# A change to a kernel

A Trainium2 kernel in raw Bass. Each change is traced through the code before it is run; then its result is given, and at the end why.

## The inputs

From the reference program:

~~~python
D_MODEL = 1024
BATCH = 1
SEQ = 256
DEPTH = 2
GRID_W = 64
CTX_LEN = 256
EPS = 1e-6
ROPE_THETA = 10000.0
Q_BLOCK = 128
FOURIER_WIDTH = D_MODEL // 4
FOURIER_GROUPS = 4
FOURIER_GROUP_DIM = FOURIER_WIDTH // FOURIER_GROUPS
DIFF_WIDTH = D_MODEL - FOURIER_WIDTH
DIFF_HEAD_DIM = 64
DIFF_V_DIM = 2 * DIFF_HEAD_DIM
DIFF_HEADS = DIFF_WIDTH // DIFF_V_DIM
IN_WIDTH_EVEN = 3 * DIFF_WIDTH + FOURIER_WIDTH
ATTN_SCALE = DIFF_HEAD_DIM ** -0.5
LAMBDA_STD = 0.1
CONV_WIDTH = 31
D_FF = -(-8 * D_MODEL // (3 * 256)) * 256
N_A_LAYERS = DEPTH // 2
N_B_LAYERS = DEPTH - N_A_LAYERS
D_RNN = D_MODEL
RG_HEADS = 4
RG_BLOCK = D_RNN // RG_HEADS
CONV_W = 4
RG_C = 8.0
HEAD_DIM = 128
N_HEADS = D_MODEL // HEAD_DIM
D_ATT = N_HEADS * HEAD_DIM
MOBA_BLOCK = 256
MOBA_TOPK = 3
Q_CHUNK = 16
NEG_INF = -1e30
_drawn_inputs = setup_inputs
def setup_inputs(seed=0):
    out = dict(first_inputs(seed))
    for name, value in second_inputs(seed + 1).items():
        if name != "x":
            out[name + "_2"] = value
    return out
def setup_inputs(seed=0):
    import zlib
    import numpy as np
    out = dict(_drawn_inputs(seed))
    spreads = {}
    factors = {'ev_lambda_q2': 8.0,
     'od_pw1_b': 8.0,
     'od_dw_b': 6.042,
     'od_ln_g': 3.55,
     'od_ln_b': 7.726,
     'od_pw2_b': 5.187,
     'norm_g_2': 5.685,
     'rg_conv_b_2': 7.574,
     'rg_b_a_2': 8.0,
     'rg_b_x_2': 8.0,
     'kv_norm_g_2': 8.0,
     'kv_mod_b_2': 8.0,
     'final_norm_g_2': 2.795}
    for name, (base, spread) in spreads.items():
        noise = np.random.default_rng([zlib.crc32(name.encode()), seed]).standard_normal(out[name].shape)
        drawn = base * np.exp(spread * noise) if base else spread * noise
        out[name] = jnp.asarray(drawn.astype(out[name].dtype))
    for name, factor in factors.items():
        out[name] = (out[name] * factor).astype(out[name].dtype)
    return out
~~~

## The kernel

This version passes the check below. Parts that the changes do not touch are left out, as marked.

~~~python
from contextlib import ExitStack
import concourse.bass as bass
from concourse import mybir
F32 = mybir.dt.float32
R32 = mybir.dt.float32r
BF16 = mybir.dt.bfloat16
ALU = mybir.AluOpType
ACT = mybir.ActivationFunctionType
AX_X = mybir.AxisListType.X
P = 128
D = 1024
KT = D // P
S = 256
NT = S // P
EPS = 1e-6
D_FF = 2816
DIFF_W = 768
HEADS = DIFF_W // P
# ... lines 19 to 59 left out
WHOLE = {"ss": NT, "ms": 1, "rstd": 1, "xn": NT, "tr": 2 * KT, "full": KT, "hi": KT, "lo": KT}
SPLIT = {"full": KT, "hi": KT, "lo": KT}
TILED = {"ss": 2 * NT, "ms": NT, "rstd": NT, "xn": NT, "tr": NT * KT, "full": NT * KT, "hi": NT * KT, "lo": NT * KT}
RESCALED = {"ss": 2 * NT, "ms": NT, "rstd": NT, "xn": NT}
GATED = {"diag": 1, "gmm": 1, "gate": 2}
PRODUCT = {**GATED, "part": 2}
STEPS = [("n_x", WHOLE), ("n_ctx", WHOLE),
         ("sub", {"ss": 12, "ms": 1, "rstd": 1, "xn": NT, "tr": 2 * HEADS, "full": HEADS, "hi": HEADS, "lo": HEADS}),
# ... lines 68 to 70 left out
         ("n_rg", {**TILED, "ss": NT}), ("rg", SPLIT), ("rg_out", PRODUCT), ("n_kv", TILED), ("n_att", {"tr": 2 * KT, **SPLIT}),
         ("ao", {"tr": 2 * KT, "hi": KT, "lo": KT}), ("att_out", PRODUCT), ("n_last", RESCALED), ("last", GATED)]
# ... lines 73 to 76 left out
        STEPS_BEFORE[_kind, _stage] = _seen.get(_kind, 0)
        _seen[_kind] = _seen.get(_kind, 0) + _count
ADDS = dict(STEPS)
AFTER_DENSE = ((4, 5), (2, 3))
AFTER_FFN = ((2, 4), (3, 5))
# ... lines 82 to 87 stand in the diff
    with ExitStack() as ctx:
        sems = {}
        def sem(name):
            if name not in sems:
                sems[name] = ctx.enter_context(nc.semaphore(name))
            return sems[name]
        def seen(kind, stage, n):
            return sem(kind), STEPS_BEFORE[kind, stage] + n
        ARENA = 16512
        def place(name, shape, offset, dtype=F32):
            return nc.alloc_sbuf_tensor_at(name, shape, dtype, offset=ARENA + offset)
        KB = 1024
# ... lines 100 to 104 left out
        BIG = 116 * KB
        xT_hi = place("xT_hi", [P, KT, S], 164 * KB, R32)
        xT_lo = place("xT_lo", [P, KT, S], 172 * KB, R32)
        x = place("x", [P, NT, D], 180 * KB)
        S1 = 188 * KB
        xn = place("xn", [P, NT, D], S1)
# ... lines 111 to 121 left out
        ident = small("ident", [P, P])
# ... lines 123 to 132 left out
        ss = small("ss", [P, 12])
# ... lines 134 to 140 left out
        rsum = small("rsum", [P, 2, 2])
# ... lines 142 to 151 left out
        ctxT_hi = place("ctxT_hi", [P, KT, S], BIG + 32 * KB, R32)
        ctxT_lo = place("ctxT_lo", [P, KT, S], BIG + 40 * KB, R32)
        qT = place("qT", [P, HEADS, S], BIG)
        kT = place("kT", [P, HEADS, KEYS], BIG + 6 * KB)
        v_tok = place("v_tok", [P, 4, DIFF_W], BIG + 18 * KB)
        f_tok = place("f_tok", [P, NT, S], BIG + 30 * KB)
        rope_cos = place("rope_cos", [P, 512], 196 * KB)
        rope_sin = place("rope_sin", [P, 512], 198 * KB)
        rot = place("rot", [P, 2, 512], S1)
        k_ctx = place("k_ctx", [P, 2, 512], S1 + 4 * KB)
        prob = place("prob", [P, 2, 2, 512], BIG + 32 * KB)
        diff = place("diff", [P, 2, 512], BIG + 40 * KB)
        diffT = place("diffT", [P, 2, 4, P], BIG + 44 * KB)
# ... lines 165 to 171 stand in the diff
        silu_g = place("silu_g", [P, NT, 256], BIG)
        hid = place("hid", [P, NT, 256], BIG + 2 * KB)
        hT_hi = place("hT_hi", [P, 2, S], BIG + 4 * KB, R32)
        hT_lo = place("hT_lo", [P, 2, S], BIG + 6 * KB, R32)
        zeros = place("zeros", [P, 512], BIG + 8 * KB, BF16)
# ... lines 177 to 208 left out
        bank = [ctx.enter_context(nc.psum_tensor(f"bank{i}", [P, 512], F32)) for i in range(8)]
# ... lines 210 to 212 left out
        s_hi, s_lo, s_used = sem("w_hi"), sem("w_lo"), sem("w_used")
        s_step, s_red, s_cols = sem("job_step"), sem("job_reduced"), sem("job_cols")
# ... lines 215 to 304 left out
        def _(pool):
# ... lines 306 to 331 left out
                    pool.wait_ge(sem("rot"), 16)
# ... lines 333 to 335 left out
            pool.wait_ge(sem("rot"), 16)
# ... lines 337 to 354 left out
            for n in range(2 * NT):
                t, cols = n // 2, slice(512 * (n % 2), 512 * (n % 2) + 512)
                pool.tensor_tensor(x[:, t, cols], x[:, t, cols], bias_gate[:, cols], ALU.add).then_inc(sem("x_bias"), 1)
# ... lines 358 to 387 left out
        def _(act):
            def split_hi(u, i=None):
                if u >= UNITS:
                    return
                n = u + ADA0
                act.wait_ge(landed[n % N_LAND], at(32 * (n // N_LAND + 1), i, 32))
                if u >= N_SPLIT:
                    act.wait_ge(s_used, at(u - N_SPLIT + 1, i, 6))
                act.activation(w_hi[u % N_SPLIT][:, :], w_land[n % N_LAND][:, :], ACT.Copy).then_inc(s_hi, 1)
            def norm_square(stage, src, junk):
                for t in range(NT):
                    act.activation(junk[:, t, :], src[:, t, :], ACT.Square,
                                   accum_out=ss[:, t:t + 1]).then_inc(sem("ss"), 1)
            def half_squares(stage, residual_steps, ns=range(2 * NT), tiles_first=False):
                for n in ns:
                    t, c = (n // 2, n % 2) if tiles_first else (n % 2, n // 2)
                    act.wait_ge(sem("xres"), residual_steps + n + 1)
                    if n >= 2:
                        act.wait_ge(*seen("ss", stage, n - 1))
                    act.activation(sq_half[:, n % 2, :], x[:, t, 512 * c:512 * c + 512], ACT.Square,
                                   accum_out=ss[:, 2 * t + c:2 * t + c + 1]).then_inc(sem("ss"), 1)
            def full_hi(stage, full, hi, ks=range(KT)):
                for n, k in enumerate(ks):
                    act.wait_ge(*seen("full", stage, n + 1))
                    act.activation(hi[:, k, :], full[:, k, :], ACT.Copy).then_inc(sem("hi"), 1)
            def tile_hi(stage, full, hi, unit, residual_steps=None):
                for n in range(NT * KT):
# ... lines 415 to 420 left out
                    act.activation(hi[:, k, t * P:t * P + P], full[:, k, t * P:t * P + P], ACT.Copy).then_inc(sem("hi"), 1)
            def gate_copy(stage, dst=None, b=4):
                dst = gate if dst is None else dst
                act.wait_ge(*seen("gmm", stage, 1))
                for h in range(2):
                    act.activation(dst[:, 512 * h:512 * h + 512], bank[b + h][:, :], ACT.Copy).then_inc(sem("gate"), 1)
# ... lines 427 to 450 left out
            act.dma_start(ident[:, :], t_in["k_ident"]).then_inc(sem("ident_in"), 16)
# ... lines 452 to 462 left out
            norm_square("n_x", x, xn)
# ... lines 464 to 471 left out
            act.activation(ada_rows[:, 0, :], bank[0][:, :], ACT.Copy).then_inc(sem("ada0_rows"), 1)
            act.wait_ge(sem("ada0_used"), ADA0)
            act.activation(ada_rows[:, 1, :], bank[1][:, :], ACT.Copy).then_inc(sem("ada0_rows"), 1)
            split_hi(0)
            split_hi(1)
            full_hi("n_x", xfull, xT_hi)
            turned = [0]
            def turn_copy(dst, h0, nh, tok):
                n = turned[0]
# ... lines 481 to 487 stand in the diff
                    for t in range(NT):
                        turn_copy(qT, 4 * c, 4 - 2 * c, t * P)
                if c in (2, 3):
                    for src in range(2):
                        for t in range(NT):
                            turn_copy(kT, 4 * (c - 2), 4 - 2 * (c - 2), (S if src == 0 else 0) + t * P)
            for c in range(5):
                if c == 2:
# ... lines 496 to 498 left out
                    act.activation(sp_c[:, 1, :], sp_c[:, 0, :], ACT.Exp, scale=-1.0).then_inc(sem("sp_exp"), 1)
                split_hi(2 * c + 2)
# ... lines 501 to 504 left out
                if c == 1:
                    act.wait_ge(sem("four_gmm"), 1)
                    act.activation(four_g[:, :, :, :].rearrange("p c f n -> p (c f n)"), bank[2][:, :], ACT.Copy).then_inc(sem("four_gs"), 1)
                    full_hi("n_ctx", ctx_full, ctxT_hi)
                if c < 2:
                    split_hi(2 * c + 3)
                if c == 1:
# ... lines 512 to 518 stand in the diff
                    for t in range(NT):
                        act.activation(k_ctx[:, t, :], bank[2 + t][:, :], ACT.Copy).then_inc(sem("in_act"), 1)
                if c == 3:
                    act.wait_ge(s_used, 8)
                    act.wait_ge(sem("turn"), 8)
# ... lines 524 to 537 stand in the diff
                    act.wait_ge(sem("d_nb"), n + 1)
                    if n >= 2:
                        act.wait_ge(sem("d_diff"), n - 1)
                    act.activation(prob[:, n % 2, c, :], bank[2 * (n % 2) + c][:, :], ACT.Exp, scale=0.125,
                                   bias=nb[:, n % 2, c:c + 1], accum_out=esum[:, n % 2, c:c + 1]).then_inc(sem("d_exp"), 1)
# ... lines 543 to 565 stand in the diff
                gate_copy(stage)
                if stage == "pw2":
                    gate_copy("pw2b", bias_gate, 6)
                if stage == "att_out":
                    gate_copy("last", last_gate, 6)
                split_hi(BASE[stage] + 4)
                half_squares(after, residual_steps, (0, 1, 2))
                split_hi(BASE[stage] + 5)
# ... lines 574 to 576 left out
            def ffn(layer, loops):
                base = BASE[f"ffn{layer}"]
                off = layer * FCH
                tile_hi(f"n_ffn{layer}", xfull, xT_hi, base + 2, 8 * layer)
                def silu(c, u, i=None):
                    act.wait_ge(s_used, at(u + 2, i, 6))
                    for t in range(NT):
                        act.activation(silu_g[:, t, :], bank[t][:, 0:256], ACT.Silu).then_inc(sem("silu_g"), 1)
                def hidden_hi(c, i=None):
                    act.wait_ge(sem("h_turn"), at(off + c + 1, i, 2))
                    act.activation(hT_hi[:, :, :].rearrange("p k s -> p (k s)"), bank[6][:, :], ACT.Copy).then_inc(sem("hT_hi"), 1)
# ... lines 588 to 610 left out
            def rows_out(stage, dst, chunks):
                for c in chunks:
# ... lines 613 to 615 left out
                    act.wait_ge(s_used, BASE[stage] + 2 * c + 2)
                    if c >= 1:
                        act.wait_ge(sem(f"{stage}_turn"), c)
                    for t in range(NT):
                        act.activation(dst[:, t, :], bank[2 * (c % 2) + t][:, :], ACT.Copy).then_inc(sem(f"{stage}_tok"), 1)
                    yield c
            tile_hi("n_pw1", xfull, xT_hi, BASE["pw1"] + 2, 4)
            for c in rows_out("pw1", ag_tok, range(4)):
# ... lines 624 to 631 left out
                for e in range(2):
                    for n in range(PE_TAPS):
                        w = COL["od_dw_w_a"] + (CONV - PE_TAPS + n) * KT + 2 * c + e
                        act.activation(tap_diag[e][:, n, :], ident[:, :], ACT.Copy, scale=pcol[:, w:w + 1]).then_inc(sem("tap_diag"), 1)
            for k in range(KT):
                act.wait_ge(sem("ln_xc"), k + 1)
                act.activation(csq[:, k, :], conv[:, k, :], ACT.Square).then_inc(sem("ln_sq"), 1)
            for k in range(KT):
# ... lines 640 to 643 left out
                act.activation(xT_hi[:, k, :], xfull[:, k, :], ACT.Copy).then_inc(sem("hi"), 1)
            dense_out("pw2", "n_ffn1", 8)
            ffn(1, (3, 2))
            act.wait_ge(*seen("ss", "n_final", 2 * NT))
            for t in range(NT):
                act.wait_ge(sem("x_final"), t + 1)
                if t == 1:
                    act.wait_ge(*seen("ss", "n_rg", 1))
                act.activation(sq_half[:, :, :].rearrange("p c n -> p (c n)"), x[:, t, :], ACT.Square,
                               accum_out=ss[:, t:t + 1]).then_inc(sem("ss"), 1)
            tile_hi("n_rg", xfull, xT_hi, BASE["rg_in"] + 2)
            base = BASE["rg_in"]
            def rg_rows(c):
                act.wait_ge(s_used, base + 2 * c + 2)
                if c >= 1:
                    act.wait_ge(sem("rg_in_turn"), c)
                for t in range(NT):
                    act.activation(rg_tok[:, t, :], bank[2 * (c % 2) + t][:, :], ACT.Copy).then_inc(sem("rg_in_tok"), 1)
# ... lines 662 to 667 left out
            def rg_sigmoids(g):
# ... lines 669 to 675 left out
                if n == 0:
                    act.wait_ge(sem("rg_conv"), RG_CONV * 4 * (h // 2 + 1))
                    for k in (2 * h, 2 * h + 1):
                        act.wait_ge(sem("rg_sig"), rg_sigs(0, k))
                        act.activation(b_seq[:, k, :], r_gate[:, k, :], ACT.Tanh, scale=sp_c[:, 7, k:k + 1]).then_inc(sem("rg_th"), 1)
# ... lines 681 to 782 left out
                act.activation(xT_hi[:, k, :], bank[4 + k // 2][:, 256 * (k % 2):256 * (k % 2) + 256], ACT.Copy).then_inc(sem("hi"), 1)
# ... lines 784 to 786 left out
        def _(dve):
# ... lines 788 to 792 left out
            def split_lo(u, i=None):
                if u >= UNITS:
                    return
                n = u + ADA0
                dve.wait_ge(s_hi, at(u + 1, i, 6))
                dve.tensor_tensor(w_lo[u % N_SPLIT][:, :], w_land[n % N_LAND][:, :],
                                  w_hi[u % N_SPLIT][:, :].bitcast(F32), ALU.subtract).then_inc(s_lo, 1)
            def job_units(q, units, i=None):
                c = 0 if JOBS[q] < V_MOD0 else 2
                for j in units:
                    dve.wait_ge(a_landed[j % 2], at(16 * (2 * q + j // 2 + 1), i, 32))
                    for e in range(2):
                        n = 2 * j + e
                        w = a_land[j % 2][:, e * D:e * D + D]
                        if n == 0:
                            if q >= 1:
                                dve.wait_ge(s_red, at(q, i, 1))
                            ins = dve.tensor_scalar(job_sum[:, :], w, silu_c[:, c, n:n + 1], None, ALU.mult)
                        else:
                            dve.wait_ge(s_step, at(8 * q + n, i, 8))
                            ins = dve.scalar_tensor_tensor(out=job_sum[:, :], in0=w, scalar=silu_c[:, c, n:n + 1],
                                                           in1=job_sum[:, :], op0=ALU.mult, op1=ALU.add)
                        ins.then_inc(s_step, 1)
            def job_cols(q, i=None):
                v = JOBS[q]
                dve.wait_ge(s_red, at(q + 1, i, 1))
                if i is None:
                    dst, bias = mcol[:, v * KT:v * KT + KT], pcol[:, v * KT + (32 if v >= V_MOD0 else 0):][:, 0:KT]
                else:
                    dst = mcol[:, bass.ds(i * KT + v * KT, KT)]
                    bias = pcol[:, bass.ds(i * KT + (v * KT + (32 if v >= V_MOD0 else 0)), KT)]
                dve.tensor_tensor(dst, COLS[:, 0:KT], bias, ALU.add).then_inc(s_cols, 1)
# ... lines 825 to 830 left out
                        dve.tensor_scalar(dst[:, t, :], src[:, t, :], rstd[:, t:t + 1], None, ALU.mult).then_inc(sem("xn"), 1)
# ... lines 832 to 839 left out
                                      ALU.subtract).then_inc(sem("lo"), 1)
# ... lines 841 to 874 left out
                dve.tensor_scalar(xn[:, t, :], x[:, t, :], rstd[:, t:t + 1], None, ALU.mult).then_inc(sem("xn"), 1)
            def tile_operand(stage, full, hi, lo, shift, banks, between, unit, squares=2 * NT):
                def low(n):
# ... lines 878 to 880 left out
                    dve.tensor_tensor(lo[:, k, cols], full[:, k, cols], hi[:, k, cols].bitcast(F32),
                                      ALU.subtract).then_inc(sem("lo"), 1)
                for n in range(NT * KT):
# ... lines 884 to 893 left out
                    if n % 4 == 0:
                        dve.wait_ge(*seen("tr", stage, n + 4))
                    dve.tensor_scalar(full[:, k, t * P:t * P + P], bank[banks[t][k // 4]][:, P * (k % 4):P * (k % 4) + P],
                                      a_col[:, k:k + 1], mc(shift, k, 1), ALU.mult, ALU.add).then_inc(sem("full"), 1)
# ... lines 898 to 906 left out
            dve.tensor_tensor(ada_sel[:, :].rearrange("p (h c) -> p h c", h=2), by_group[:, 0, :, 0:2], by_group[:, 1, :, 0:2],
                              ALU.add).then_inc(sem("ada_sel"), 1)
# ... lines 909 to 915 left out
            for n, dst in enumerate((mcol[:, 0:2 * KT], mcol_ctx[:, :])):
                dve.tensor_tensor(dst.rearrange("p (v h b) -> p v h b", v=2, h=2), turned[:, :, :, :, n], bias0,
                                  ALU.add).then_inc(sem("ada0_cols"), 1)
# ... lines 919 to 925 left out
            def lambda_dots():
# ... lines 927 to 929 left out
                for n in range(2):
                    dve.tensor_tensor_reduce(lam_junk[:, n, :], lam_in[:, 2 * n, :], lam_in[:, 2 * n + 1, :], 1.0, 0.0,
                                             ALU.mult, ALU.add, lam_tmp[:, n:n + 1]).then_inc(sem("lam_dot"), 1)
# ... lines 933 to 935 left out
                dve.scalar_tensor_tensor(out=sp_c[:, 0, :], in0=sp_c[:, 2, :], scalar=2.0, in1=lam,
                                         op0=ALU.mult, op1=ALU.add).then_inc(sem("sp_abs"), 1)
            def softplus_lambda():
                dve.wait_ge(sem("lam_exp"), 1)
                link(dve.tensor_tensor(lam_tmp[:, 4:5], lam_tmp[:, 3:4], lam_tmp[:, 2:3], ALU.subtract))
                link(dve.tensor_scalar(lam_tmp[:, 5:6], lam_tmp[:, 4:5], -(1.0 - SUB_SCALE), None, ALU.add))
                dve.wait_ge(sem("sp_exp"), 1)
                link(dve.tensor_scalar(sp_c[:, 3, :], sp_c[:, 1, :], 2.0, None, ALU.add))
                link(dve.reciprocal(sp_c[:, 4, :], sp_c[:, 3, :]))
                link(dve.tensor_tensor(sp_c[:, 3, :], sp_c[:, 1, :], sp_c[:, 4, :], ALU.mult))
                link(dve.tensor_tensor(sp_c[:, 4, :], sp_c[:, 3, :], sp_c[:, 3, :], ALU.mult))
                link(dve.tensor_scalar(sp_c[:, 5, :], sp_c[:, 4, :], 1.0 / 17, 1.0 / 15, ALU.mult, ALU.add))
                for n in range(13, 0, -2):
                    link(dve.tensor_tensor(sp_c[:, 5, :], sp_c[:, 5, :], sp_c[:, 4, :], ALU.mult))
                    link(dve.tensor_scalar(sp_c[:, 5, :], sp_c[:, 5, :], 1.0 / n, None, ALU.add))
                link(dve.tensor_tensor(sp_c[:, 5, :], sp_c[:, 5, :], sp_c[:, 3, :], ALU.mult))
                link(dve.scalar_tensor_tensor(out=sp_c[:, 5, :], in0=sp_c[:, 5, :], scalar=2.0, in1=sp_c[:, 2, :],
                                              op0=ALU.mult, op1=ALU.add))
                dve.tensor_scalar(sp_c[:, 7, :], sp_c[:, 5, :], -RG_C, None, ALU.mult).then_inc(sem("sp_done"), 1)
            ITS = [(h, t) for h in range(HEADS) for t in range(NT)]
            def row_max(n):
                b = n % 2
                if n >= 2:
                    dve.wait_ge(sem("d_exp"), 2 * (n - 1))
                for c in range(2):
                    dve.wait_ge(sem("d_s"), 2 * n + c + 1)
                    dve.reduce_max(mx[:, b, c:c + 1], bank[2 * b + c][:, :], AX_X).then_inc(sem("d_mx"), 1)
                dve.wait_ge(sem("d_mx"), 2 * n + 2)
                dve.tensor_scalar(nb[:, b, :], mx[:, b, :], -0.125, None, ALU.mult).then_inc(sem("d_nb"), 1)
            dve.wait_ge(sem("rope_in"), 16)
            def rotate(src, t, n):
# ... lines 967 to 976 left out
                dve.tensor_tensor(o4[:, :, 0, :], c4[:, :, 0, :], s4[:, :, 1, :], ALU.subtract).then_inc(sem("rot"), 1)
                dve.tensor_tensor(o4[:, :, 1, :], s4[:, :, 0, :], c4[:, :, 1, :], ALU.add).then_inc(sem("rot"), 1)
            plan = [((s_used, 2), 0, 512, 0), ((s_used, 4), 2, 256, 2), ((sem("in_lat"), 1), 0, 512, 4),
                    ((sem("in_lat"), 2), 0, 256, 8)]
            def take(c):
# ... lines 982 to 985 left out
                for t in range(NT):
                    if c or t:
                        dve.wait_ge(sem("rot"), 4 * c + 2 * t)
                    rotate(bank[b + t], t, n)
                    if c == 1:
                        dve.tensor_copy(f_tok[:, t, :], bank[b + t][:, 256:512]).then_inc(sem("f_tok"), 1)
                    if c == 3:
                        dve.tensor_copy(v_tok[:, NT + t, 0:256], bank[b + t][:, 256:512]).then_inc(sem("v_lat"), 1)
            split_lo(2)
            norm_stats("n_ctx", ctx_x, ctx_x)
            split_lo(3)
            lambda_dots()
            take(0)
            split_lo(4)
            full_lo("n_ctx", ctx_full, ctxT_hi, ctxT_lo, bank[4:8], lambda k: b_col[:, k:k + 1],
                    lambda k: mcol_ctx[:, k:k + 1], whole=True)
            split_lo(5)
            take(1)
            job_units(0, range(1))
            split_lo(6)
            take(2)
            job_units(0, (1,))
            split_lo(7)
            job_units(0, (2,))
# ... lines 1010 to 1040 stand in the diff
                    row_max(n + 1)
                dve.wait_ge(sem("d_exp"), 2 * n + 2)
                if n >= 2:
                    dve.wait_ge(sem("d_o"), n - 1)
                link(dve.reciprocal(rsum[:, b, :], esum[:, b, :]))
                link(dve.tensor_scalar(rsum[:, b, 1:2], rsum[:, b, 1:2], esum[:, b, 0:1], lam_tmp[:, 5:6], ALU.mult, ALU.mult))
                if n >= 2:
# ... lines 1048 to 1057 stand in the diff
                dve.tensor_tensor(o, o, rstd[:, t * HEADS:t * HEADS + HEADS].unsqueeze(2).broadcast_to([P, HEADS, P]),
# ... lines 1059 to 1064 stand in the diff
                split_lo(BASE[stage] + 3)
                if stage == "out":
                    job_units(3, (0, 1))
                if stage == "pw2":
                    job_units(9, (2, 3))
# ... lines 1070 to 1073 left out
                residual(0, 1, 1, (s_used, BASE[stage] + 2))
                split_lo(BASE[stage] + 4)
                if stage == "out":
                    job_units(3, (2,))
# ... lines 1078 to 1080 left out
                split_lo(BASE[stage] + 5)
                return [(1, 1, 3, (s_used, BASE[stage] + 4))]
            mod_cols(pc("ffn_norm_g", 0, KT), 4)
            left = dense_residual("out", "n_ffn0")
            def ffn(layer, loops, first_job, left):
# ... lines 1086 to 1092 left out
                def hidden_lo(c, i=None):
                    dve.wait_ge(sem("hT_hi"), at(off + c + 1, i, 2))
                    dve.tensor_tensor(hT_lo[:, :, :].rearrange("p k s -> p (k s)"), bank[6][:, :],
                                      hT_hi[:, :, :].rearrange("p k s -> p (k s)").bitcast(F32),
                                      ALU.subtract).then_inc(sem("hT_lo"), 1)
# ... lines 1098 to 1103 left out
                dve.wait_ge(s_cols, first_job)
# ... lines 1105 to 1165 left out
            def conv_whole(c):
                dve.wait_ge(sem("conv_pe"), c + 1)
                for k in (2 * c, 2 * c + 1):
                    dve.wait_ge(sem("conv"), last_step[k])
                    dve.tensor_tensor(conv[:, k, :], conv[:, k, :], bank[6][:, 256 * (k % 2):256 * (k % 2) + 256],
                                      ALU.add).then_inc(sem("conv_whole"), 1)
# ... lines 1172 to 1185 left out
            for k in range(KT):
                dve.wait_ge(sem("conv_whole"), k + 1)
                dve.tensor_tensor(conv[:, k, :], conv[:, k, :], mean[:, :], ALU.subtract).then_inc(sem("ln_xc"), 1)
# ... lines 1189 to 1191 left out
            dve.tensor_scalar(ms[:, 0:NT], bank[4][:, 0:S].rearrange("p (t s) -> p t s", t=NT)[:, :, 0], 1.0 / D, EPS,
                              ALU.mult, ALU.add).then_inc(sem("ms"), 1)
# ... lines 1194 to 1203 left out
                                  ALU.subtract).then_inc(sem("lo"), 1)
# ... lines 1205 to 1273 left out
                                  ALU.subtract).then_inc(sem("lo"), 1)
# ... lines 1275 to 1286 left out
            for stage in ("kv", "att_in"):
                if stage == "att_in":
                    job_cols(16)
                    dve.wait_ge(s_cols, 17)
                    mod_cols(pc("norm_g_2", KT, KT), V_MOD1 + 1)
                    dve.wait_ge(s_used, BASE["att_in"])
# ... lines 1293 to 1340 left out
            for k in range(KT):
                dve.wait_ge(*seen("hi", "ao", k + 1))
                dve.tensor_tensor(xT_lo[:, k, :], bank[4 + k // 2][:, 256 * (k % 2):256 * (k % 2) + 256],
                                  xT_hi[:, k, :].bitcast(F32), ALU.subtract).then_inc(sem("lo"), 1)
# ... lines 1345 to 1350 left out
            for t in range(NT):
                if t == 1:
                    tile_normed("n_last", 1)
                dve.wait_ge(*seen("xn", "n_last", t + 1))
                dve.tensor_tensor(xn[:, t, :], xn[:, t, :], last_gate[:, :], ALU.mult).then_inc(sem("result"), 1)
        @block.tensor
        def _(pe):
# ... lines 1358 to 1361 left out
            def unit_wait(u, i=None):
                pe.wait_ge(s_lo, at(u + 1, i, 6))
            def half(u, j, hi, lo, banks, last=None, ready=None, ts=range(NT), ks=range(4), part=False):
                wh = w_hi[u % N_SPLIT][:, :].rearrange("p (k n) -> p k n", k=4)
                wl = w_lo[u % N_SPLIT][:, :].rearrange("p (k n) -> p k n", k=4)
                for t in ts:
                    for k in ks:
                        if ready is not None and ADDS[ready]["lo"] == NT * KT:
                            pe.wait_ge(*seen("lo", ready, KT * t + 4 * j + k + 1))
                        elif ready is not None and t == 0:
                            pe.wait_ge(*seen("lo", ready, min(4 * j + k + 1, ADDS[ready]["lo"])))
                        kt = 4 * j + k
                        ins = three(banks[t][:, :], hi[:, kt, t * P:t * P + P], lo[:, kt, t * P:t * P + P],
                                    wh[:, k, :], wl[:, k, :], kt == 0, kt == KT - 1)
                    if part and j == 1 and t == 0:
                        ins.then_inc(sem("part"), 1)
                if last is not None:
                    ins.then_inc(last, 1)
                return ins
            def turn_norm(stage, src, banks):
                pe.wait_ge(*seen("xn", stage, NT))
                for k in range(KT):
                    for t in range(NT):
                        pe.transpose(banks[k // 2][:, 256 * (k % 2) + t * P:256 * (k % 2) + t * P + P],
                                     src[:, t, k * P:k * P + P], ident[:, :]).then_inc(sem("tr"), 1)
            def turn_tile(stage, t, banks):
                pe.wait_ge(*seen("xn", stage, t + 1))
                for k in range(KT):
                    pe.transpose(bank[banks[t][k // 4]][:, P * (k % 4):P * (k % 4) + P],
                                 xn[:, t, k * P:k * P + P], ident[:, :]).then_inc(sem("tr"), 1)
            def first_chunk(stage, u, banks, turned=False):
                if not turned:
                    turn_tile(stage, 0, banks)
                for j in range(2):
                    unit_wait(u + j)
                    half(u + j, j, xT_hi, xT_lo, bank[0:2], None, stage, (0,))
                turn_tile(stage, 1, banks)
                for j in range(2):
                    half(u + j, j, xT_hi, xT_lo, bank[0:2], s_used, stage, (1,))
            def gate_mm(stage, src=None, b=4):
                src = gate if src is None else src
                pe.wait_ge(*seen("diag", stage, 1))
                for h in range(2):
                    ins = pe.matmul(bank[b + h][:, :], ones[:, :], src[:, 512 * h:512 * h + 512], start=True, stop=True)
                ins.then_inc(sem("gmm"), 1)
# ... lines 1407 to 1412 stand in the diff
                        gate_mm("last", last_gate, 6)
                return mid
            def job_reduce(q, i=None):
                pe.wait_ge(s_step, at(8 * q + 8, i, 8))
                if q >= 1:
                    pe.wait_ge(s_cols, at(q, i, 1))
                for k in range(KT):
                    ins = pe.matmul(COLS[:, k:k + 1], job_sum[:, k * P:k * P + P], ones[:, 0:1], start=True, stop=True)
                ins.then_inc(s_red, 1)
            pe.wait_ge(sem("ident_in"), 16)
            pe.wait_ge(sem("ones"), 2)
            def turn_rows(g, dst):
                pe.wait_ge(sem(f"prow{g}"), 16 * len(ROW_GROUPS[g]))
                n = sum(k for _, k in ROW_GROUPS[g])
                pe.transpose(dst[:, 0:n], prow[0:n, g, :], ident[0:n, 0:n]).then_inc(sem("prow_tr"), 1)
# ... lines 1428 to 1433 left out
            for n in range(ADA0):
# ... lines 1435 to 1442 left out
                if n == 5:
                    turn_rows(1, bank[5])
                    pe.wait_ge(sem("cols_in"), 2)
                    turn_norm("n_x", xn, bank[4:8])
# ... lines 1447 to 1451 left out
            def turn_heads(c):
                nh = 4 if c % 2 == 0 else 2
                rot_need = {0: 4, 1: 8, 2: 12, 3: 16}[c]
                for src in range(1 if c < 2 else 2):
                    for t in range(NT):
                        n = turned[0]
                        turned[0] += 1
                        if src == 0:
                            pe.wait_ge(sem("rot"), rot_need - 2 * (1 - t))
                        else:
                            pe.wait_ge(sem("in_act"), {2: t + 1, 3: 2 + 2 * t + 1}[c])
                        if n >= 2:
# ... lines 1464 to 1476 stand in the diff
                    for j in range(2):
                        u = 2 * c + j
                        if side == 0:
                            unit_wait(u)
                        hi, lo = (xT_hi, xT_lo) if side == 0 else (ctxT_hi, ctxT_lo)
                        if c == 2 and side == 1 and j == 0:
                            pe.wait_ge(*seen("lo", "n_ctx", KT))
                        last = s_used if side == len(events[c]) - 1 else None
                        ins = half(u, j, hi, lo, bank[b:b + 2], last, "n_x" if c == 0 else None)
                    if last is None:
                        ins.then_inc(sem("in_lat"), 1)
                    if c == 1:
                        pe.wait_ge(*seen("full", "n_ctx", KT))
                    if c >= 1 and side == 0:
                        turn_heads(c - 1)
                    if c >= 3 and side == 0:
                        job_reduce(c - 3)
                if c == 0:
# ... lines 1495 to 1498 left out
                    for m in range(2):
                        for f in range(2):
                            ins = pe.matmul(bank[2][:, 256 * m + P * f:256 * m + P * f + P], four_c[:, m, :], four_w[:, f, :],
                                            start=True, stop=True)
# ... lines 1503 to 1515 stand in the diff
                b = n % 2
                if n >= 2:
                    pe.wait_ge(sem("d_exp"), 2 * (n - 1))
                for c in range(2):
                    pe.matmul(bank[2 * b + c][:, :], qT[64 * c:64 * c + 64, h, t * P:t * P + P],
# ... lines 1521 to 1567 stand in the diff
                    if before is not None:
                        before(c)
                    u = BASE[stage] + 2 * c
                    banks = bank[2 * (c % 2):2 * (c % 2) + 2]
                    if c == 0 and turn_banks is not None:
                        first_chunk(ready, u, turn_banks, turn_banks == AFTER_DENSE)
                    elif c == 1 and parts and n_chunks == 2:
                        for t in range(NT):
                            for j in range(2):
                                if t == 0:
                                    unit_wait(u + j)
                                last = s_used if t == 1 else None
                                if (t, j) != (1, 1) or norm_after is None:
                                    half(u + j, j, xT_hi, xT_lo, banks, last, None, (t,), part=True)
                                else:
                                    half(u + 1, 1, xT_hi, xT_lo, banks, None, None, (1,), (0, 1))
                                    turn_tile(norm_after, 0, AFTER_DENSE)
                                    half(u + 1, 1, xT_hi, xT_lo, banks, last, None, (1,), (2, 3))
                    else:
                        for j in range(2):
                            unit_wait(u + j)
                            half(u + j, j, xT_hi, xT_lo, banks, s_used, ready if c == 0 else None,
# ... lines 1590 to 1597 left out
            def ffn(layer, loops, first_job):
                base = BASE[f"ffn{layer}"]
                off = layer * FCH
                def up(c, u, i=None):
                    for j in range(2):
                        unit_wait(u + j, i)
                        half(u + j, j, xT_hi, xT_lo, bank[0:2], s_used)
                def down(c, u, i=None, last=False):
                    unit_wait(u, i)
# ... lines 1607 to 1618 left out
                    ins.then_inc(s_used, 1)
# ... lines 1620 to 1764 left out
                                 xn[:, t, k * P:k * P + P], ident[:, :]).then_inc(sem("tr"), 1)
# ... lines 1766 to 1827 left out
                                 ao[:, t, k * P:k * P + P], ident[:, :]).then_inc(sem("tr"), 1)
# ... lines 1829 to 1831 left out
def constants():
    import numpy as np
    ident = np.eye(P, dtype=np.float32)
# ... lines 1835 to 1842 left out
    dft = np.concatenate([np.cos(a), np.sin(a)], axis=1).astype(np.float32)
# ... lines 1844 to 1866 left out
~~~

## The check

Each version is built for the chip and then run in the instruction-level simulator with its race detector on. The run must end, and the outputs must be finite and agree with the reference within bounds. A version can fail by a data race, a semaphore race, a deadlock, NaN or inf, wrong values, a read of memory that it has not written, or a refusal by the build. The simulator fills memory that was never written with NaN and refuses most reads of bytes that still belong to an earlier tile. The race detector takes semaphore waits and drains, with what follows from them, as order. Queue order serves between TensorE's matmuls and transposes, except in the row-tile case below; on another engine it does not order a compute instruction's write after an earlier compute instruction's read, whatever the distance. It also counts as data races, when nothing orders them, two engines on one PSUM bank and 32-partition quadrant, reads included; two matmuls from different row tiles of one tiling mode into one bank and quadrant; and two Pool instructions in which different Q7 cores both read or both write the same 16 partitions, the cores being counted from each operand's start partition. A wait on an engine's compute instruction covers its earlier compute instructions. Most reads of SBUF or PSUM bytes last written under another tensor's name are refused, padding included.

## Change 1, to the kernel above

~~~diff
--- before.py
+++ after.py
@@ -82,6 +82,10 @@
 RG_GROUPS = [(0, 0), (0, 1), (1, 0), (1, 1), (0, 2), (0, 3), (1, 2), (1, 3)]
 def rg_sigs(n, k):
     return 2 * RG_GROUPS.index((n, k // 2)) + k % 2 + 1
+def turn_bank(n):
+    return 4 if n < 4 else 4 + n % 2
+def o_bank(n):
+    return 5 if n < 4 else 6 + n % 2
 def at(base, i=None, step=0):
     return base if i is None else i * step + base
 def build(nc, t_in, out):
@@ -165,7 +169,7 @@
         o_tok = place("o_tok", [P, NT, DIFF_W], S1)
         o_full = place("o_full", [P, HEADS, S], BIG + 40 * KB)
         dft = place("dft", [P, NT, 512], 196 * KB)
-        ftT = place("ftT", [P, 2, 512], S1 + 4 * KB)
+        ftT = place("ftT", [P, 2, 512], BIG)
         four_c = place("four_c", [P, 2, P], BIG + 26 * KB)
         four_w = place("four_w", [P, 2, P], BIG + 27 * KB)
         sq_junk = place("sq_junk", [P, 2, P], S1 + 6 * KB)
@@ -481,7 +485,7 @@
                 turned[0] += 1
                 act.wait_ge(sem("turn"), n + 1)
                 act.activation(dst[:, h0:h0 + nh, tok:tok + P],
-                               bank[(4, 6)[n % 2]][:, 0:nh * P].rearrange("p (h s) -> p h s", h=nh),
+                               bank[(4, 6 if n < 8 else 5)[n % 2]][:, 0:nh * P].rearrange("p (h s) -> p h s", h=nh),
                                ACT.Copy).then_inc(sem("turn_out"), 1)
             def turns(c):
                 if c in (0, 1):
@@ -512,7 +516,7 @@
                     act.wait_ge(*seen("lo", "n_ctx", KT))
                 if c >= 1:
                     turns(c - 1)
-                if c >= 2:
+                if c in (2, 3):
                     split_hi(2 * c + 3)
                 if c == 2:
                     act.wait_ge(s_used, 6)
@@ -524,14 +528,6 @@
                     for t in range(NT):
                         act.activation(k_ctx[:, t, 0:256], bank[2 + t][:, 0:256], ACT.Copy).then_inc(sem("in_act"), 1)
                         act.activation(v_tok[:, t, 0:256], bank[2 + t][:, 256:512], ACT.Copy).then_inc(sem("in_act"), 1)
-                if c == 4:
-                    for src, tile in ((0, NT), (1, 0)):
-                        act.wait_ge(*((sem("in_lat"), 3) if src == 0 else (s_used, 10)))
-                        for t in range(NT):
-                            act.activation(v_tok[:, tile + t, 256:768], bank[2 * src + t][:, :], ACT.Copy).then_inc(sem("in_act"), 1)
-            for f in range(2):
-                act.wait_ge(sem("four_ft"), f + 1)
-                act.activation(ftT[:, f, :], bank[4 + f][:, :], ACT.Copy).then_inc(sem("four_fts"), 1)
             ITS = [(h, t) for h in range(HEADS) for t in range(NT)]
             def exps(n):
                 for c in range(2):
@@ -543,23 +539,40 @@
             def head_out(n):
                 h, t = ITS[n]
                 act.wait_ge(sem("d_pv"), n + 1)
-                act.activation(o_tok[:, t, h * P:h * P + P], bank[6 + n % 2][:, 0:P], ACT.Copy,
-                               scale=rsum[:, n % 2, 0:1]).then_inc(sem("d_o"), 1)
+                o = o_tok[:, t, h * P:h * P + P]
+                act.activation(o, bank[o_bank(n)][:, 0:P], ACT.Copy, scale=rsum[:, n % 2, 0:1]).then_inc(sem("d_o"), 1)
+                if n >= 2:
+                    act.wait_ge(*seen("ss", "sub", n - 1))
+                act.wait_ge(sem("d_o"), n + 1)
+                act.activation(sq_junk[:, n % 2, :], o, ACT.Square,
+                               accum_out=ss[:, t * HEADS + h:t * HEADS + h + 1]).then_inc(sem("ss"), 1)
+            def late_values(src):
+                act.wait_ge(*((sem("in_lat"), 3) if src == 0 else (s_used, 10)))
+                for t in range(NT):
+                    act.activation(v_tok[:, (NT if src == 0 else 0) + t, 256:768], bank[6 + t][:, :], ACT.Copy).then_inc(sem("in_act"), 1)
             exps(0)
-            act.wait_ge(sem("four_y"), 1)
-            for f in range(2):
-                act.activation(xT_hi[:, HEADS + f, :], bank[6][:, 256 * f:256 * f + 256], ACT.Copy).then_inc(sem("four_hi"), 1)
+            late_values(0)
             for n in range(len(ITS)):
                 if n + 1 < len(ITS):
                     exps(n + 1)
                 act.wait_ge(sem("d_turn"), n + 1)
                 if n >= 2:
                     act.wait_ge(sem("d_pv"), n - 1)
-                act.activation(diffT[:, n % 2, :, :].rearrange("p k s -> p (k s)"), bank[4 + n % 2][:, :], ACT.Copy).then_inc(sem("d_diffT"), 1)
+                act.activation(diffT[:, n % 2, :, :].rearrange("p k s -> p (k s)"), bank[turn_bank(n)][:, :], ACT.Copy).then_inc(sem("d_diffT"), 1)
                 if n >= 1:
                     head_out(n - 1)
+                if n == 1:
+                    split_hi(11)
+                if n == 2:
+                    late_values(1)
             head_out(len(ITS) - 1)
+            for f in range(2):
+                act.wait_ge(sem("four_ft"), f + 1)
+                act.activation(ftT[:, f, :], bank[f][:, :], ACT.Copy).then_inc(sem("four_fts"), 1)
             full_hi("sub", o_full, xT_hi, range(HEADS))
+            act.wait_ge(sem("four_y"), 1)
+            for f in range(2):
+                act.activation(xT_hi[:, HEADS + f, :], bank[6][:, 256 * f:256 * f + 256], ACT.Copy).then_inc(sem("four_hi"), 1)
             def dense_out(stage, after, residual_steps):
                 split_hi(BASE[stage] + 2)
                 split_hi(BASE[stage] + 3)
@@ -1010,31 +1023,10 @@
             split_lo(8)
             job_units(0, (3,))
             take(3)
+            split_lo(9)
+            softplus_lambda()
+            row_max(0)
             job_cols(0)
-            job_units(1, (0,))
-            softplus_lambda()
-            split_lo(9)
-            job_units(1, (1,))
-            split_lo(10)
-            job_units(1, (2, 3))
-            job_cols(1)
-            job_units(2, (0,))
-            split_lo(11)
-            job_units(2, range(1, 4))
-            row_max(0)
-            for f in range(2):
-                dve.wait_ge(sem("four_hi"), 2)
-                dve.tensor_tensor(xT_lo[:, HEADS + f, :], bank[6][:, 256 * f:256 * f + 256],
-                                  xT_hi[:, HEADS + f, :].bitcast(F32), ALU.subtract).then_inc(sem("four_lo"), 1)
-            job_cols(2)
-            def head_square(n):
-                h, t = ITS[n]
-                dve.wait_ge(sem("d_o"), n + 1)
-                o = o_tok[:, t, h * P:h * P + P]
-                if n >= 2:
-                    dve.wait_ge(*seen("ss", "sub", n - 1))
-                dve.tensor_tensor_reduce(sq_junk[:, n % 2, :], o, o, 1.0, 0.0, ALU.mult, ALU.add,
-                                         ss[:, t * HEADS + h:t * HEADS + h + 1]).then_inc(sem("ss"), 1)
             for n, (h, t) in enumerate(ITS):
                 b = n % 2
                 if n + 1 < len(ITS):
@@ -1048,10 +1040,18 @@
                     dve.wait_ge(sem("d_turn"), n - 1)
                 dve.scalar_tensor_tensor(out=diff[:, b, :], in0=prob[:, b, 1, :], scalar=rsum[:, b, 1:2],
                                          in1=prob[:, b, 0, :], op0=ALU.mult, op1=ALU.add).then_inc(sem("d_diff"), 1)
-                if n >= 2:
-                    head_square(n - 2)
-            for n in (len(ITS) - 2, len(ITS) - 1):
-                head_square(n)
+                if n == 0:
+                    split_lo(10)
+                    job_units(1, (0,))
+                if n == 1:
+                    job_units(1, (1, 2))
+                if n == 2:
+                    split_lo(11)
+                    job_units(1, (3,))
+                if n == 5:
+                    job_cols(1)
+                if n in (5, 7, 9, 11):
+                    job_units(2, ((n - 5) // 2,))
             norm_stats("sub", None, None, 12, P)
             for t in range(NT):
                 o = o_tok[:, t, :].rearrange("p (h e) -> p h e", h=HEADS)
@@ -1059,6 +1059,13 @@
                                   ALU.mult).then_inc(sem("xn"), 1)
             link(dve.tensor_scalar(a_col[:, 0:1], pc("ev_subln_g"), SUB_SCALE, None, ALU.mult))
             full_lo("sub", o_full, xT_hi, xT_lo, bank[2:5], lambda k: a_col[:, 0:1], None, range(HEADS), 12)
+            dve.wait_ge(sem("four_hi"), 2)
+            for f in range(2):
+                dve.tensor_tensor(xT_lo[:, HEADS + f, :], bank[6][:, 256 * f:256 * f + 256],
+                                  xT_hi[:, HEADS + f, :].bitcast(F32), ALU.subtract).then_inc(sem("four_lo"), 1)
+            job_cols(2)
+            dve.wait_ge(s_cols, 3)
+            dve.wait_ge(sem("four_ft"), 2)
             gate_diag("out", mc(2))
             def dense_residual(stage, after):
                 split_lo(BASE[stage] + 2)
@@ -1407,6 +1414,8 @@
             def gate_mid(stage):
                 def mid():
                     gate_mm(stage)
+                    if stage == "out":
+                        pe.wait_ge(sem("four_lo"), 2)
                     if stage == "pw2":
                         gate_mm("pw2b", bias_gate, 6)
                     if stage == "att_out":
@@ -1464,13 +1473,13 @@
                             pe.wait_ge(sem("turn_out"), n - 1)
                         buf = rot if src == 0 else k_ctx
                         for h in range(nh):
-                            ins = pe.transpose(bank[(4, 6)[n % 2]][:, h * P:h * P + P], buf[:, t, h * P:h * P + P], ident[:, :])
+                            ins = pe.transpose(bank[(4, 6 if n < 8 else 5)[n % 2]][:, h * P:h * P + P], buf[:, t, h * P:h * P + P], ident[:, :])
                         ins.then_inc(sem("turn"), 1)
             turned = [0]
             bank_read = [[("ada0_rows", 2)], [("cols_in", 5)], [("rot", 4)], [("rot", 8), ("f_tok", 2)], [("rot", 12)],
                          [("in_act", 2)], [("rot", 16), ("v_lat", 2)], [("in_act", 6)]]
-            events = [[(0, 0)], [(1, 2)], [(2, 0), (3, 2)], [(4, 0), (5, 2)], [(6, 0), (7, 2)]]
-            for c in range(5):
+            events = [[(0, 0)], [(1, 2)], [(2, 0), (3, 2)], [(4, 0), (5, 2)]]
+            for c in range(4):
                 for side, (event, b) in enumerate(events[c]):
                     for name, n in bank_read[event]:
                         pe.wait_ge(sem(name), n)
@@ -1503,13 +1512,6 @@
                     ins.then_inc(sem("four_gmm"), 1)
                     turn_norm("n_ctx", ctx_x, bank[4:8])
                     pe.wait_ge(sem("four_gs"), 1)
-            pe.wait_ge(sem("dft_in"), 16)
-            pe.wait_ge(sem("f_tok"), 2)
-            pe.wait_ge(sem("turn_out"), 12)
-            for f in range(2):
-                for t in range(NT):
-                    ins = pe.matmul(bank[4 + f][:, :], f_tok[:, t, f * P:f * P + P], dft[:, t, :], start=t == 0, stop=t == NT - 1)
-                ins.then_inc(sem("four_ft"), 1)
             ITS = [(h, t) for h in range(HEADS) for t in range(NT)]
             def scores(n):
                 h, t = ITS[n]
@@ -1521,47 +1523,81 @@
                               kT[64 * c:64 * c + 64, h, :], start=True, stop=True).then_inc(sem("d_s"), 1)
             def turn_diff(n):
                 pe.wait_ge(sem("d_diff"), n + 1)
-                if n >= 2:
-                    pe.wait_ge(sem("d_diffT"), n - 1)
+                if n == 0:
+                    pe.wait_ge(sem("turn_out"), 12)
+                elif n == 5:
+                    pe.wait_ge(sem("d_o"), 4)
+                else:
+                    pe.wait_ge(sem("d_diffT"), n if n < 5 else n - 1)
                 for k in range(4):
-                    ins = pe.transpose(bank[4 + n % 2][:, k * P:k * P + P], diff[:, n % 2, k * P:k * P + P], ident[:, :])
+                    ins = pe.transpose(bank[turn_bank(n)][:, k * P:k * P + P], diff[:, n % 2, k * P:k * P + P], ident[:, :])
                 ins.then_inc(sem("d_turn"), 1)
             def diff_v(n):
                 h, t = ITS[n]
                 pe.wait_ge(sem("d_diffT"), n + 1)
-                if n >= 2:
-                    pe.wait_ge(sem("d_o"), n - 1)
+                if n == 0:
+                    pe.wait_ge(sem("turn_out"), 12)
+                elif n in (4, 5):
+                    pe.wait_ge(sem("in_act"), 10)
+                else:
+                    pe.wait_ge(sem("d_o"), n if n < 4 else n - 1)
                 for k in range(4):
-                    ins = pe.matmul(bank[6 + n % 2][:, 0:P], diffT[:, n % 2, k, :], v_tok[:, k, h * P:h * P + P],
+                    ins = pe.matmul(bank[o_bank(n)][:, 0:P], diffT[:, n % 2, k, :], v_tok[:, k, h * P:h * P + P],
                                     start=k == 0, stop=k == 3)
                 ins.then_inc(sem("d_pv"), 1)
-            pe.wait_ge(sem("in_act"), 10)
+            def late_value_products(src, j):
+                u = 8 + j
+                if src == 0:
+                    unit_wait(u)
+                hi, lo = (xT_hi, xT_lo) if src == 0 else (ctxT_hi, ctxT_lo)
+                return half(u, j, hi, lo, bank[6:8], s_used if src == 1 else None)
+            pe.wait_ge(sem("turn_out"), 8)
+            pe.wait_ge(s_cols, 1)
+            late_value_products(0, 0)
+            pe.wait_ge(sem("rot"), 16)
             pe.wait_ge(sem("v_lat"), 2)
             scores(0)
+            pe.wait_ge(sem("in_act"), 6)
             scores(1)
+            turn_heads(3)
+            late_value_products(0, 1).then_inc(sem("in_lat"), 1)
+            for n in range(len(ITS)):
+                if n + 2 < len(ITS):
+                    scores(n + 2)
+                turn_diff(n)
+                if n == 6:
+                    pe.wait_ge(s_cols, 2)
+                if n >= 1:
+                    diff_v(n - 1)
+                if n == 0:
+                    pe.wait_ge(sem("in_act"), 8)
+                    late_value_products(1, 0)
+                if n == 1:
+                    late_value_products(1, 1)
+                if n == 4:
+                    pe.wait_ge(sem("in_act"), 10)
+                    job_reduce(1)
+            diff_v(len(ITS) - 1)
+            pe.wait_ge(sem("dft_in"), 16)
+            pe.wait_ge(sem("f_tok"), 2)
+            pe.wait_ge(sem("d_exp"), 2 * len(ITS))
+            for f in range(2):
+                for t in range(NT):
+                    ins = pe.matmul(bank[f][:, :], f_tok[:, t, f * P:f * P + P], dft[:, t, :], start=t == 0, stop=t == NT - 1)
+                ins.then_inc(sem("four_ft"), 1)
+            pe.wait_ge(sem("d_o"), len(ITS))
+            job_reduce(2)
+            pe.wait_ge(*seen("xn", "sub", NT))
+            for h in range(HEADS):
+                for t in range(NT):
+                    pe.transpose(bank[2 + h // 2][:, 256 * (h % 2) + t * P:256 * (h % 2) + t * P + P],
+                                 o_tok[:, t, h * P:h * P + P], ident[:, :]).then_inc(sem("tr"), 1)
             pe.wait_ge(sem("four_fts"), 2)
             for f in range(2):
                 for n in range(2):
                     ins = pe.matmul(bank[6][:, 256 * f:256 * f + 256], four_g[:, n, f, :],
                                     ftT[:, f, 256 * n:256 * n + 256], start=n == 0, stop=n == 1)
             ins.then_inc(sem("four_y"), 1)
-            job_reduce(2)
-            for n in range(len(ITS)):
-                if n + 2 < len(ITS):
-                    scores(n + 2)
-                turn_diff(n)
-                if n == 1:
-                    pe.wait_ge(sem("four_lo"), 2)
-                if n == 2:
-                    pe.wait_ge(s_cols, 3)
-                if n >= 1:
-                    diff_v(n - 1)
-            diff_v(len(ITS) - 1)
-            pe.wait_ge(*seen("xn", "sub", NT))
-            for h in range(HEADS):
-                for t in range(NT):
-                    pe.transpose(bank[2 + h // 2][:, 256 * (h % 2) + t * P:256 * (h % 2) + t * P + P],
-                                 o_tok[:, t, h * P:h * P + P], ident[:, :]).then_inc(sem("tr"), 1)
             def dense(stage, n_chunks, ready=None, after=None, before=None, parts=True, job=(), turn_banks=None,
                       norm_after=None, mid=None):
                 for c in range(n_chunks):
~~~

### Trace

1. The hunks in order.
   - `turn_bank` and `o_bank` are new: turns use bank 4 and outputs bank 5 for n < 4; later, 4 + n%2 and 6 + n%2.
   - `ftT` moves from S1 + 4 KB to BIG, over `qT`.
   - Head turns n >= 8 alternate banks 4 and 5 instead of 4 and 6, on ACT and PE.
   - ACT: `split_hi(2c+3)` no longer at c == 4; the c == 4 value copies and early `ftT` copies go; `late_values` reads banks 6 and 7.
   - ACT: `head_out` now also squares into `ss`; `split_hi(11)` and `late_values(1)` sit in the head loop; the Fourier copies follow it.
   - DVE: after `take(3)` come `split_lo(9)`, `softplus_lambda()`, `row_max(0)`, `job_cols(0)`; jobs 1 and 2 spread through the head loop; `head_square` goes; `four_lo` and `job_cols(2)` come late.
   - PE: `gate_mid` waits on `four_lo`; the unit loop has four chunks; the Fourier products move to the end; new late products, and new waits in `turn_diff` and `diff_v`.

2. Head turns. Chunks 0, 1, 2, 3 give 2, 2, 4, 4 turns, so n = 0..11. `pe.wait_ge(sem("turn_out"), 8)` covers n = 0..7, the last users of bank 6. Turns 8..11 use banks 4 and 5 on both engines, and the `turn_out >= n - 1` wait keeps each bank's reader ahead of its next writer. Bank 6 is therefore free for the late products.

3. Counts on `in_act` and `in_lat`. Chunk 2 gives 2 and chunk 3 gives 4, so `in_act` is 6; `late_values(0)` brings 8 and `late_values(1)` 10. `in_lat` gets one each from chunks 2 and 3 and the third from `late_value_products(0, 1).then_inc(...)`. `s_used` is 8 after four chunks, then 9 and 10 from source 1. The new waits name reachable values.

4. Banks in the head loop. `turn_diff(5)` takes bank 5 after `d_o` 4, which covers `head_out(3)`. `diff_v(4)` and `diff_v(5)` take banks 6 and 7 after `in_act` 10, so the late values have been copied out and heads 2 and up have their `v_tok`. For n >= 6, `d_o` n - 1 covers the reader of n - 2. Each bank has its own ordering wait.

5. `COLS` is defined in a left-out line. The old code waited for `s_cols` 3 just before `diff_v(1)` wrote bank 7, and the new code waits for `s_cols` 1 before writing banks 6 and 7, so it appears to be in bank 7. That explains why the new wait is there; its effect does not depend on the bank.

6. Can PE meet that wait? The PE stream after the unit loop is:
   `pe.wait_ge(sem("turn_out"), 8)`, `pe.wait_ge(s_cols, 1)`, `late_value_products(0, 0)`, `pe.wait_ge(sem("rot"), 16)`, `pe.wait_ge(sem("v_lat"), 2)`, `scores(0)`.
   So `scores(0)` is not issued before `s_cols` reaches 1. Among the printed lines only `job_cols` increments `s_cols`: `...bias, ALU.add).then_inc(s_cols, 1)`. The protocol agrees: `job_reduce(q)` for q >= 1 waits for `s_cols` q, so the value 1 means `job_cols(0)` is done.

7. Where does DVE run `job_cols(0)`? The new order is `take(3)`, `split_lo(9)`, `softplus_lambda()`, `row_max(0)`, `job_cols(0)`. With n = 0, `row_max` skips its `d_exp` wait and, for c = 0, executes `dve.wait_ge(sem("d_s"), 1)`. The increments of `d_s` are on the matmuls inside `scores`, `.then_inc(sem("d_s"), 1)`. No call to `scores` precedes the one in step 6: the unit loop has only `half`, `turn_heads`, `job_reduce` and the Fourier gate work.
   Thus DVE holds at `d_s >= 1`, with `job_cols(0)` behind it in its own stream. PE holds at `s_cols >= 1`, with `scores(0)` behind that. Each waits on the other.

8. Could an earlier `job_cols(0)` break the cycle? The old code called it once, directly after `take(3)`, before `row_max(0)`; the line is kept as context and the `+` lines are placed above it. The DVE lines up to there hold `job_units(0, ...)`, splits and `take` calls, with no `job_cols`. A second call would also upset the `s_cols` 2 and 3 counts. The Trainium skill's architecture page says that each engine has its own instruction stream and that engines synchronize only through semaphores, so nothing lets `job_cols(0)` pass a blocked wait.

9. Is everything before the cycle reachable? `job_reduce(0)` runs at c == 3 after `job_units(0, (3,))`, so `s_red` 1 arrives. `take(3)` needs `in_lat` 2, given by chunk 3's latent side. `split_lo(9)` needs `split_hi(9)` at ACT c == 3. That depends on `s_used` by a left-out `N_SPLIT`; slot reuse over a step of 6 and the space below BIG point to 3, needing `s_used` 7. Both engines thus reach the blocking waits.

10. ACT does not release them. In its c == 4 pass, `turns(3)` waits for `turn` 9, and `turn_heads(3)` follows `scores(1)` on PE, so ACT stops too. Its later `exps(0)` needs `d_nb` from `row_max(0)`.

11. Remaining places, briefly. `ftT` over `qT`: `four_ft` is issued after the `d_exp` wait for all heads, so the last scores have read `qT` before ACT writes `ftT`. `sq_junk` and `ss` writes wait two heads back. The `four_lo` wait in `gate_mid` is met by DVE before `gate_diag("out")`. The order of the DMAs feeding the jobs is left out.

12. Weighing. The cycle in steps 6 and 7 holds on every schedule, since both waits are unconditional and lie in fixed program order. It is met before any of the rearranged head work, and no race shows before it. The forecast is a run that never ends: PE on `s_cols` 1, DVE on `d_s` 1.

Verdict before the run: it deadlocks (chance of passing: 3 in 100).

### Result

The version deadlocked.

~~~text
DeadlockException: Deadlock detected!
simulate(): machine quiescent with 29 timeline(s) still parked — deadlock:
  core 0 I-2471: parked on SemWait { wait: SyncWait { sync_type: semaphore, id: 224, ant_name: Some("d_s"), wait_mode: sem_ge_imm, wait_value: Some(1), wait_reg: None }, receive_overhead_ns: 7 }
  core 0 I-4921: parked on SemWait { wait: SyncWait { sync_type: semaphore, id: 113, ant_name: Some("job_cols"), wait_mode: sem_ge_imm, wait_value: Some(1), wait_reg: None }, receive_overhead_ns: 12 }
  core 0 I-563: parked on SemWait { wait: SyncWait { sync_type: semaphore, id: 111, ant_name: Some("job_step"), wait_mode: sem_ge_imm, wait_value: Some(10), wait_reg: None }, receive_overhead_ns: 8 }
  core 0 I-7972: parked on SemWait { wait: SyncWait { sync_type: semaphore, id: 109, ant_name: Some("w_lo"), wait_mode: sem_ge_reg, wait_value: None, wait_reg: Some("SP_tmp_235") }, receive_overhead_ns: 0 }
[cut]
~~~

## Trying a fix

Steps 6 and 7 found it: the message parks `d_s` at 1 and `job_cols` at 1, so `job_cols(0)` must precede `row_max(0)`. Behind it, `prob`, `diff` and `diffT` overlie `ctxT_hi` and `ctxT_lo`, now read inside the head loop; they move over `xT_hi` and `xT_lo`.

~~~diff
--- before.py
+++ after.py
@@ -164,7 +164,7 @@
         rot = place("rot", [P, 2, 512], S1)
         k_ctx = place("k_ctx", [P, 2, 512], S1 + 4 * KB)
-        prob = place("prob", [P, 2, 2, 512], BIG + 32 * KB)
-        diff = place("diff", [P, 2, 512], BIG + 40 * KB)
-        diffT = place("diffT", [P, 2, 4, P], BIG + 44 * KB)
+        prob = place("prob", [P, 2, 2, 512], 164 * KB)
+        diff = place("diff", [P, 2, 512], 172 * KB)
+        diffT = place("diffT", [P, 2, 4, P], 176 * KB)
         o_tok = place("o_tok", [P, NT, DIFF_W], S1)
         o_full = place("o_full", [P, HEADS, S], BIG + 40 * KB)
@@ -551,6 +551,6 @@
                 for t in range(NT):
                     act.activation(v_tok[:, (NT if src == 0 else 0) + t, 256:768], bank[6 + t][:, :], ACT.Copy).then_inc(sem("in_act"), 1)
+            late_values(0)
             exps(0)
-            late_values(0)
             for n in range(len(ITS)):
                 if n + 1 < len(ITS):
@@ -1026,6 +1026,6 @@
             split_lo(9)
             softplus_lambda()
+            job_cols(0)
             row_max(0)
-            job_cols(0)
             for n, (h, t) in enumerate(ITS):
                 b = n % 2
~~~

`job_reduce(0)` precedes PE's wait, so `job_cols(0)` can finish. `late_values(0)` before `exps(0)` waits for `in_lat` 3, after the last read of `xT_hi` and `xT_lo`; 8 + 4 + 4 KB fit there exactly, and their rewrite follows the last `d_pv`. Late context products then read intact operands. The left-out DMA order and the left-out place of `mid` remain risks, so a pass is likely but not sure. Chance of passing: 70 in 100.

The patched version passed the check.

The run confirms the patch as a whole, though not on a chip. The swapped `job_cols(0)` cures the wait cycle. It is not the only order that would: `scores(0)` issued ahead of PE's wait for `s_cols` 1, behind its own waits for `rot` 16 and `v_lat` 2, would break the cycle too (not run). Moving `prob`, `diff` and `diffT` closes an overlap that the code shows but no run displayed, so that part is not proven alone. `exps(0)` now waits for `in_lat` 3, which the new places require; the overlap with `late_value_products(0, 1)` that the change allowed it is given up. The rest of the change stays.

## Why change 1 failed

The deciding rule comes from a skill page: each engine has its own instruction stream and they synchronize only through semaphores. Before the change, `job_cols(0)` followed `take(3)`, ahead of `row_max(0)`, and needed only `s_red` 1, which `job_reduce(0)` gives in PE's fourth chunk. Both waits are unconditional in the code, so a chip would be harmed: it would hang too (not run).

The trace in hindsight. Step 7 decided it, together with step 6, and both hold on this point. Step 7's list of what the unit loop holds leaves out `turn_norm("n_ctx", ctx_x, bank[4:8])`, which increments `tr` and not `d_s`, so its conclusion stands. The result settles step 9's doubt about reaching both waits. Steps 5 and 9 leaned on left-out lines, the bank of `COLS` and `N_SPLIT` taken as 3; neither value carries the finding.

Step 11 checked `ftT` over `qT` but not `prob`, `diff` and `diffT` over `ctxT_hi` and `ctxT_lo`. The old ACT stream waited for `s_used` 10 before `exps(0)`; the change moved that wait to `late_values(1)` and PE's late context products into the head loop, behind `scores(0)`, and with these moves went the order that protected the context operands. The order of the job DMAs, which step 11 left open, did not stop the patched version.

To carry over. When a semaphore-synchronised kernel gets a new wait on one engine or a reordered call on another, list what each engine must pass before the increment the other awaits, and check that the two lists do not lead back to each other. When reads move later, check also what shares their operands' bytes.
